# A change to a kernel

A Trainium2 kernel in raw Bass. Each change is traced through the code before it is run; then its result is given, and at the end why.

## The inputs

From the reference program:

~~~python
D_MODEL = 1024
BATCH = 1
SEQ = 128
DEPTH = 2
DEC_BATCH = 1
DEC_SEQ = 512
PAST_LEN = 128
GRID_W = 64
HEAD_DIM = 64
N_HEADS_A = 8
N_KV_A = 2
N_HEADS_B = 8
N_KV_B = 2
A_WIDTH = N_HEADS_A * HEAD_DIM
B_WIDTH = N_HEADS_B * HEAD_DIM
KV_WIDTH_A = N_KV_A * HEAD_DIM
KV_WIDTH_B = N_KV_B * HEAD_DIM
C_WIDTH = 512
C_GROUPS = 4
C_GROUP_DIM = C_WIDTH // C_GROUPS
CHUNK = 128
BLOCK = 128
WINDOW = 128
N_BRANCH = 3
IN_WIDTH = 2 * A_WIDTH + 2 * KV_WIDTH_A + 2 * B_WIDTH + 2 * KV_WIDTH_B + 3 * C_WIDTH
ROPE_BASE = 10000.0
ROPE_FREQS = HEAD_DIM // 4
EPS = 1e-6
NEG_INF = -1e30
DEEPNORM_ALPHA = (2 * DEPTH) ** 0.25
DEEPNORM_BETA = (8 * DEPTH) ** -0.25
kernel_name = 'hybrid_flow_prefix_trunk_step'
_drawn_inputs = setup_inputs
def setup_inputs(seed: int = 0) -> dict:
    key = jax.random.key(seed)
    ks = jax.random.split(key, 32)
    nrm = lambda k, shape, s: jax.random.normal(k, shape, jnp.float32) * s
    D = D_MODEL
    cache_shape = (DEC_BATCH, DEPTH, PAST_LEN, N_KV_A, HEAD_DIM)
    return {
        'x_prompt': nrm(ks[0], (BATCH, SEQ, D), 1.0),
        'x_sample': nrm(ks[1], (DEC_BATCH, DEC_SEQ, D), 1.0),
        'cache_a_k': nrm(ks[2], cache_shape, 1.0),
        'cache_a_v': nrm(ks[3], cache_shape, 1.0),
        'cache_b_k': nrm(ks[4], (DEC_BATCH, DEPTH, PAST_LEN, N_KV_B, HEAD_DIM), 1.0),
        'cache_b_v': nrm(ks[5], (DEC_BATCH, DEPTH, PAST_LEN, N_KV_B, HEAD_DIM), 1.0),
        'c': nrm(ks[6], (DEC_BATCH, D), 1.0),
        'c_ctx': nrm(ks[7], (D,), 1.0),
        'w_mod': nrm(ks[8], (DEPTH, D, 3 * D), D ** -0.5),
        'b_mod': nrm(ks[9], (DEPTH, 3 * D), 0.02),
        'w_in': nrm(ks[10], (DEPTH, D, IN_WIDTH), D ** -0.5),
        'q_norm': 1.0 + nrm(ks[11], (DEPTH, HEAD_DIM), 0.02),
        'k_norm': 1.0 + nrm(ks[12], (DEPTH, HEAD_DIM), 0.02),
        'sink': nrm(ks[13], (DEPTH, N_HEADS_B), 0.5),
        'sgu_g': 1.0 + nrm(ks[14], (DEPTH, C_WIDTH), 0.02),
        'sgu_b': nrm(ks[15], (DEPTH, C_WIDTH), 0.02),
        'w_spatial': nrm(ks[16], (DEPTH, C_GROUPS, CHUNK, CHUNK), CHUNK ** -0.5),
        'b_spatial': nrm(ks[17], (DEPTH, C_GROUPS, CHUNK), 0.02),
        'w_proj_a': nrm(ks[18], (DEPTH, A_WIDTH, D), A_WIDTH ** -0.5 * DEEPNORM_BETA),
        'w_proj_b': nrm(ks[19], (DEPTH, B_WIDTH, D), B_WIDTH ** -0.5 * DEEPNORM_BETA),
        'w_proj_c': nrm(ks[20], (DEPTH, C_WIDTH, D), C_WIDTH ** -0.5 * DEEPNORM_BETA),
        'w_gate': nrm(ks[21], (DEPTH, D, N_BRANCH * D), D ** -0.5),
        'b_gate': nrm(ks[22], (DEPTH, N_BRANCH * D), 0.02),
        'w_out': nrm(ks[23], (DEPTH, D, D), D ** -0.5 * DEEPNORM_BETA),
        'ln_g': 1.0 + nrm(ks[24], (DEPTH, D), 0.02),
        'ln_b': nrm(ks[25], (DEPTH, D), 0.02),
    }
def setup_inputs(seed=0):
    import zlib
    import numpy as np
    out = dict(_drawn_inputs(seed))
    spreads = {}
    factors = {'cache_a_k': 8.0,
     'cache_a_v': 8.0,
     'cache_b_k': 8.0,
     'cache_b_v': 8.0,
     'q_norm': 8.0,
     'k_norm': 9.53,
     'sink': 59.109,
     'sgu_g': 24.467,
     'sgu_b': 24.123,
     'b_spatial': 23.631,
     'b_gate': 8.0}
    for name, (base, spread) in spreads.items():
        noise = np.random.default_rng([zlib.crc32(name.encode()), seed]).standard_normal(out[name].shape)
        drawn = base * np.exp(spread * noise) if base else spread * noise
        out[name] = __import__('jax').numpy.asarray(drawn.astype(out[name].dtype))
    for name, factor in factors.items():
        out[name] = (out[name] * factor).astype(out[name].dtype)
    return out
~~~

## The kernel

This version passes the check below. Parts that the changes do not touch are left out, as marked.

~~~python
from contextlib import ExitStack
import numpy as np
import concourse.bass as bass
from concourse import mybir
P = 128
F32 = mybir.dt.float32
F32R = mybir.dt.float32r
ALU = mybir.AluOpType
ACT = mybir.ActivationFunctionType
AX = mybir.AxisListType
D = 1024
DEPTH = 2
T = 5
TOK = T * P
HALF = TOK // 2
HD = 64
NKV = 2
GRP = 4
KT_D = D // P
BW = 512
KT_B = BW // P
COLS = 256
UK = 4
RAW = 3
RING = 4
EPS = 1e-6
ALPHA = (2 * DEPTH) ** 0.25
NEG = -1e30
CACHE = T
UNIT = 1024
BANKS = 8
IN_GROUPS = {"q_a": (0, 512), "kv_a": (512, 256), "g_a": (768, 512),
             "q_b": (1280, 512), "kv_b": (1792, 256), "g_b": (2048, 512),
             "u_c": (2560, 512), "v_c": (3072, 512), "g_c": (3584, 512)}
QUERY_TILES = (1, 2, 3, 4, 0)
HEADS = NKV * GRP
def key_slots(branch, tile):
    if tile == 0:
        return [(0, None)]
    if branch == "a":
        return [(s, None) for s in (1, 2, 3, 4, CACHE)]
    band = [(s, {-1: "before", 0: None, 1: "after"}[s - tile]) for s in (tile - 1, tile, tile + 1) if 1 <= s < T]
    return band + [(CACHE, None)]
def layer_order():
    order, units, split_units, uses, last_use = [], [], [], {}, {}
    waiting, turned = [], []
    def use(kind, index, rows, col, width):
        mine = []
        nk = UNIT // width
        for k0 in range(0, rows, nk):
            units.append((kind, index, k0, nk, col, width))
            mine.append(len(split_units))
            split_units.append(len(units) - 1)
        return mine
    def evacuate(n):
        ready = turned[:]
        del turned[:]
        for _ in range(min(n, len(waiting))):
            name, t = waiting.pop(0)
            order.append(("in", name, t))
            turned.append((name, t))
        for name, t in ready:
            br = name[-1]
            if name.startswith("kv"):
                order.append(("kt", br, t))
                if t == T - 1:
                    order.append(("kt", br, CACHE))
            if name.startswith("q"):
                order.extend([("qt", br, kv, t) for kv in range(NKV)])
    def dense(name, heavy):
        col, width = IN_GROUPS[name]
        mine = use("in", 0, KT_D, col, width)
        uses[name] = mine
        for n, u in enumerate(mine):
            order.append(("mm", name, n))
            last_use[u] = ("mm", name, n)
            if n == len(mine) - 1:
                evacuate(T)
                waiting.extend((name, t) for t in range(T))
            evacuate(1 if n < len(mine) - 1 else 2 if heavy else T)
    def flush():
        while waiting or turned:
            evacuate(T)
    def attention(br):
        n = HEADS * T
        order.extend([("s", br, 0), ("s", br, 1)])
        for i in range(n + 3):
            if i < n:
                order.append(("pt", br, i))
            if i + 2 < n:
                order.append(("s", br, i + 2))
            if 1 <= i <= n:
                order.append(("pv", br, i - 1))
            if i >= GRP + 1 and (i - 2) % GRP == GRP - 1:
                order.append(("ot", br, (i - 2) // GRP))
    def gates(r):
        for g in range(D // COLS):
            gate = use("gate", 0, KT_D, r * D + g * COLS, COLS)
            proj = use("proj", r, KT_B, g * COLS, COLS)
            for j in (2 * g, 2 * g + 1):
                uses[("z", r, j)] = gate
                uses[("y", r, j)] = proj
            if (r, g) == (2, D // COLS - 1):
                order.extend([("z", r, 2 * g), ("bc", 7 + g), ("z", r, 2 * g + 1)])
                order.extend([("m", j) for j in range(2 * g)])
                order.extend([("y", r, 2 * g), ("y", r, 2 * g + 1)])
            else:
                order.append(("z", r, 2 * g))
                if r == 2 and g:
                    order.append(("bc", 7 + g))
                order.extend([("y", r, 2 * g), ("z", r, 2 * g + 1), ("y", r, 2 * g + 1)])
            for u in gate:
                last_use[u] = ("z", r, 2 * g + 1)
            for u in proj:
                last_use[u] = ("y", r, 2 * g + 1)
            if r == 2:
                order.append(("mod", 8 + g))
    for b in range(8):
        units.extend([("mod", 0, 0, UK, b * COLS, COLS), ("mod", 0, UK, UK, b * COLS, COLS)])
        order.append(("mod", b))
    order.append(("cols",))
    order.extend([("h", j) for j in range(KT_D)])
    for r, br in enumerate("ab"):
        dense("kv_" + br, True)
        dense("q_" + br, True)
        dense("g_" + br, False)
        flush()
        attention(br)
        gates(r)
    for name in ("v_c", "g_c", "u_c"):
        dense(name, False)
    flush()
    for g in range(KT_B):
        order.append(("mix", g))
        if g:
            order.append(("ct", g - 1))
    order.append(("ct", KT_B - 1))
    gates(2)
    order.extend([("m", j) for j in range(KT_D - 2, KT_D)] + [("bc", 11)])
    uses["out0"] = use("out", 0, KT_D, 0, 512)
    uses["out1"] = use("out", 0, KT_D, 512, 512)
    for n, u in enumerate(uses["out0"]):
        order.append(("mm", "out0", n))
        last_use[u] = ("mm", "out0", n)
    order.extend([("out", 0, t) for t in range(T)] + [("out", 1, t) for t in range(T)])
    after = {}
    for n in range(RING, len(split_units)):
        after.setdefault(last_use[n - RING], []).append(n)
    for n, e in enumerate([("cols",), ("cols",), ("h", 3), ("h", 5), ("h", 7)][:RING]):
        after.setdefault(e, []).append(n)
    full = []
    for e in order:
        full.append(e)
        full.extend(("split", n) for n in after.get(e, []))
    return full, units, split_units, uses, last_use
ORDER, UNITS, SPLIT_UNITS, USES, LAST_USE = layer_order()
def bank_plan():
    place, former, count, holder = {}, {}, [0] * BANKS, [None] * BANKS
    taken, busy, clock = [-1] * BANKS, {}, 0
    def take(stage, banks, first=None, hold=False):
        nonlocal clock
        clock += 1
        if first is None:
            options = [b for b in range(0, BANKS, banks) if not any(b + i in busy.values() for i in range(banks))]
            first = min(options, key=lambda b: max(taken[b:b + banks]))
        if hold:
            busy[stage] = first
        place[stage] = (first, count[first])
        count[first] += 1
        former[stage] = sorted({holder[b] for b in range(first, first + banks)} - {None}, key=str)
        for b in range(first, first + banks):
            holder[b] = stage
            taken[b] = clock
    for e in ORDER:
        kind = e[0]
        busy.pop(e, None)
        if kind in ("mod", "bc", "kt", "qt"):
            take(e, 1)
        elif kind in ("cols", "h", "z", "y", "mix", "ct"):
            take(e, 2)
        elif kind == "mm" and e[2] == 0:
            for t in range(T):
                take(("out", 0, t) if e[1] == "out0" else ("in", e[1], t), 1, hold=True)
        elif kind == "out" and e[1] == 1:
            take(e, 1)
        elif kind == "s":
            take(e, 2, 2 * (e[2] % 2))
        elif kind == "ot":
            holder[6 + e[2] % 2] = e
    return place, former
PLACE, FORMER = bank_plan()
def build(nc, a, outs):
    with ExitStack() as ctx:
        def sb(name, shape, dt=F32):
            return ctx.enter_context(nc.sbuf_tensor(name, shape, dt))
        def sem(name):
            return ctx.enter_context(nc.semaphore(name))
        x = sb("x", [P, T, D])
        h_hi, h_lo = sb("h_hi", [P, KT_D, TOK], F32R), sb("h_lo", [P, KT_D, TOK], F32R)
        o_hi, o_lo = sb("o_hi", [P, KT_B, TOK], F32R), sb("o_lo", [P, KT_B, TOK], F32R)
        w_hi, w_lo = sb("w_hi", [P, RING, UNIT], F32R), sb("w_lo", [P, RING, UNIT], F32R)
        raw = sb("raw", [P, RAW, UNIT])
        ident = sb("ident", [P, P])
        ident_r = sb("ident_r", [P, P], F32R)
        mask_r = sb("mask_r", [P, 2, P], F32R)
        pick = sb("pick", [P, 2, P])
        silu_c = sb("silu_c", [P, KT_D, 32])
        c_in = sb("c_in", [P, 2, KT_D])
        rope = sb("rope", [P, T - 1, 2, HD])
        norm = sb("norm", [P, 2, 2, HD])
        table = sb("table", [P, 2, T - 1, 2, HD])
        sink = sb("sink", [P, 2 * GRP])
        b_mod_col = sb("b_mod_col", [P, 2 * KT_D])
        b_gate_col = sb("b_gate_col", [P, 3 * KT_D])
        b_sp_col = sb("b_sp_col", [P, KT_B])
        w_sp_t = sb("w_sp_t", [P, KT_B, P])
        cache_k = sb("cache_k", [P, 2, NKV, 2, HD])
        k_st = sb("k_st", [P, 3, NKV, 2, HD])
        cache_v = sb("cache_v", [P, 2, P])
        ada = sb("ada", [P, 2 * KT_D, 2])
        bn = sb("bn", [P, T, 2, 6])
        mv = sb("mv", [P, T, 2])
        rstd = sb("rstd", [P, T])
        nmr = sb("nmr", [P, T])
        with_eps = sb("with_eps", [P, 8])
        minus_half = sb("minus_half", [P, 8])
        ssq = sb("ssq", [P, 2, HEADS])
        rqk = sb("rqk", [P, 2, HEADS])
        top = sb("top", [P, 2 * GRP])
        neg_top = sb("neg_top", [P, 2 * GRP])
        psums = sb("psums", [P, 2 * GRP])
        psink = sb("psink", [P, 2 * GRP])
        rinv = sb("rinv", [P, 2, GRP])
        at0 = (nc.sbuf_base + 63) // 64 * 64
        MERGE = 20480
        ARENA = 59904
        sb("phase_memory", [P, (MERGE + ARENA + 64) // 4])
        def at(name, offset, shape, dt=F32):
            size = int(np.prod(shape[1:])) * 4
            assert offset + size <= MERGE + ARENA, name
            return nc.alloc_sbuf_tensor_at(name, shape, dt, offset=at0 + offset)
        merge = at("merge", 0, [P, KT_D, TOK])
        xn = at("xn", 0, [P, T, D])
        A0 = MERGE
# ... lines 245 to 272 left out
        ps = ctx.enter_context(nc.psum_tensor("ps", [P, BANKS, 512], F32))
        def slot(b, banks=2):
            return ps[:, b:b + banks, :].rearrange("p b n -> p (b n)")
# ... lines 276 to 315 left out
            def __init__(self, eng, step):
                self.eng, self.step, self.n = eng, step, {}
            def did(self, instruction, semaphore=None):
                s = semaphore or self.step
                instruction.then_inc(s, 1)
                self.n[s.name] = self.n.get(s.name, 0) + 1
                return s, self.n[s.name]
            def count(self, semaphore):
                return self.n.get(semaphore.name, 0)
        def wait_filled(eng, stage):
            s, k = PLACE[stage]
            eng.wait_ge(filled[s], k + 1)
            return s
        def wait_drained(eng, stage):
            s, k = PLACE[stage]
            eng.wait_ge(drained[s], k + 1)
        def raw_at(n):
            return n % RAW, 16 * (n // RAW + 1)
        with nc.Block() as block:
            @block.sync
            def _(sp):
                sp.dma_start(x[:, 0, :], a["x_prompt"][0]).then_inc(loaded, 16)
                for t in range(1, T):
                    sp.dma_start(x[:, t, :], a["x_sample"][0, (t - 1) * P:t * P, :]).then_inc(loaded, 16)
            @block.scalar
            def _(act):
                act.dma_start(c_in[:, 0, :], a["c_ctx"].rearrange("(j p) -> p j", p=P), allow_slow_non_contiguous=True).then_inc(setup, 16)
                act.dma_start(c_in[:, 1, :], a["c"][0].rearrange("(j p) -> p j", p=P), allow_slow_non_contiguous=True).then_inc(setup, 16)
                act.dma_start(rope[:, :, :, :], a["rope"]).then_inc(loaded, 16)
                act.wait_ge(setup, 32)
                act.wait_ge(consts, 1)
                act.activation(silu_c[:, :, 0:2], c_in[:, :, :].rearrange("p s j -> p j s"), ACT.Silu).then_inc(act_step, 1)
                act.wait_ge(act_step, 1)
            @block.gpsimd
            def _(pool):
                mine = [0]
                def step(ins):
                    mine[0] += 1
                    ins.then_inc(consts, 1)
                    pool.wait_ge(consts, mine[0])
                step(pool.memset(silu_c[:, :, :], 0.0))
                step(pool.memset(minus_half[:, :], -0.5))
# ... lines 358 to 371 left out
            def _(dve):
                dve.wait_ge(consts, 16)
                dve.tensor_copy(ident_r[:, :], ident[:, :]).then_inc(dve_step, 1)
                dve.tensor_copy(mask_r[:, :, :].rearrange("p s n -> p (s n)"), hf[:, 0, 0:2 * P]).then_inc(dve_step, 1)
                dve.wait_ge(dve_step, 2)
        with nc.Fori(0, DEPTH) as layer:
# ... lines 378 to 382 left out
            N_UNITS_MAIN = len(UNITS)
            def of_layer(name):
                src = a[name]
                return src[(bass.ds(layer, 1),) + (slice(None),) * (len(src.shape) - 1)]
            def unit_source(kind, index, k0, nk, col, width):
                w = w_of[(kind, index) if kind == "proj" else kind]
                rows = w[bass.ds(layer, 1), k0 * P:(k0 + nk) * P, col:col + width]
                return rows.rearrange("a (k p) n -> p (a k) n", p=P)
            with nc.Block() as block:
                def normalise(act, tally, t):
                    act.wait_ge(nmr_ready, t + 1)
                    tally.did(act.activation(x[:, t, :], x[:, t, :], ACT.Identity, bias=nmr[:, t:t + 1],
                                             scale=rstd[:, t:t + 1]), x_normed)
                def apply_ln_g(dve, did, t):
                    dve.wait_ge(x_normed, t + 1)
                    did(dve.tensor_tensor(x[:, t, :], x[:, t, :], ln_g_bc[:, :], ALU.mult), x_scaled)
                def add_ln_b(pool, did, t):
                    pool.wait_ge(x_scaled, t + 1)
                    did(pool.tensor_tensor(x[:, t, :], x[:, t, :], ln_b_bc[:, :], ALU.add), x_done)
                    if t == T - 1:
                        pool.wait_ge(x_done, T)
                @block.sync
                def _(sp):
                    for n in range(N_UNITS_MAIN):
                        r, full = raw_at(n)
                        if n >= RAW:
                            m = n - RAW
                            kind, _, k0, _, col, _ = UNITS[m]
                            if kind == "mod" and k0 == 0:
                                sp.wait_ge(mod_half, col // COLS + 1)
                            elif kind == "mod":
# ... lines 414 to 419 left out
                def _(pe):
                    tally = Tally(pe, pe_step)
                    def begin(stage):
                        for f in FORMER[stage]:
                            if f[0] == "ot":
                                pe.wait_ge(ot_done, TILE_NO[f[1:]] + 1)
                            else:
                                wait_drained(pe, f)
                        return PLACE[stage][0]
                    def split_product(out, st_hi, st_lo, mv_hi, mv_lo, start, stop):
                        pe.matmul(out, st_hi, mv_hi, start=start, stop=False)
                        pe.matmul(out, st_hi, mv_lo, start=False, stop=False)
                        return pe.matmul(out, st_lo, mv_hi, start=False, stop=stop)
                    def ring(u, k):
                        width = UNITS[SPLIT_UNITS[u]][5]
                        cols = slice(k * width, (k + 1) * width)
                        return w_hi[:, u % RING, cols], w_lo[:, u % RING, cols]
                    def tile_product(stage, u, k_first, ready):
                        _, _, _, nk, _, width = UNITS[SPLIT_UNITS[u]]
                        t, b = stage[2], PLACE[stage][0]
                        for k in range(nk):
                            kk = k_first + k
                            if ready is not None:
                                pe.wait_ge(ready, kk + 1)
                            wh, wl = ring(u, k)
                            tok = slice(t * P, (t + 1) * P)
                            last = split_product(ps[:, b, 0:width], h_hi[:, kk, tok], h_lo[:, kk, tok], wh, wl,
                                                 kk == 0, kk == KT_D - 1)
                        return last
                    def unit_pass(name, n):
                        kind = ("out", 0) if name == "out0" else ("in", name)
                        u = USES[name][n]
                        pe.wait_ge(w_ready, u + 1)
                        ready = {"kv_a": h_ready, "out0": m_ready}.get(name)
                        nk = UNITS[SPLIT_UNITS[u]][3]
                        final = n == len(USES[name]) - 1
                        for t in range(T):
                            stage = kind + (t,)
                            if n == 0:
                                begin(stage)
                            last = tile_product(stage, u, n * nk, ready if t == 0 else None)
                            if final:
                                tally.did(last, filled[PLACE[stage][0]])
                        if not final:
                            tally.did(last, w_used)
                    def channel_rows(stage, act_hi, act_lo, kt):
                        j = stage[2]
                        s = begin(stage)
                        mine = USES[stage]
                        c = (j % 2) * P
                        for k in range(kt):
                            if j % 2 == 0 and k % UK == 0:
                                pe.wait_ge(w_ready, mine[k // UK] + 1)
                            wh, wl = ring(mine[k // UK], k % UK)
                            for part, (w, acts) in enumerate(((wh, act_hi), (wh, act_lo), (wl, act_hi))):
                                for half in range(2):
                                    last = pe.matmul(ps[:, s + half, 0:HALF], w[:, c:c + P],
                                                     acts[:, k, half * HALF:(half + 1) * HALF],
                                                     start=k == 0 and part == 0, stop=k == kt - 1 and part == 2)
                        tally.did(last, filled[s])
                    for e in ORDER:
                        kind = e[0]
                        if kind == "mod" and e[1] < 8:
                            s = begin(e)
                            for half in range(2):
# ... lines 485 to 523 left out
                        elif kind == "h":
# ... lines 525 to 530 left out
                            tally.did(last, filled[s])
                        elif kind == "mm":
                            unit_pass(*e[1:])
                        elif kind == "kt":
# ... lines 535 to 555 left out
                        elif kind == "s":
# ... lines 557 to 564 left out
                            for col, width, src in key_runs(keys):
                                masks = [(n, m) for n, (_, m) in enumerate(keys) if m and col <= n * P < col + width]
                                pe.matmul(slot(s)[:, col:col + width], q, k_hi[:, kv, src:src + width],
                                          start=True, stop=False)
                                last = pe.matmul(slot(s)[:, col:col + width], q, k_lo[:, kv, src:src + width],
                                                 start=False, stop=not masks)
                                for n, m in masks:
                                    last = pe.matmul(slot(s)[:, n * P:(n + 1) * P], ident_r[:, :],
# ... lines 573 to 575 left out
                        elif kind == "pt":
                            _, br, i = e
                            keys = key_slots(br, QUERY_TILES[i // HEADS])
                            wait_drained(pe, ("s", br, i))
                            na, nb = PT_COUNT[(br, i)]
                            if na:
                                pe.wait_ge(pt_a, na)
                            if nb:
                                pe.wait_ge(pt_b, nb)
                            first = pt_split(len(keys))
                            for n in range(len(keys)):
                                bank, col = (4, n) if n < first else (5, n - first)
                                last = pe.transpose(ps[:, bank, col * P:(col + 1) * P],
                                                    prob[:, i % 2, n * P:(n + 1) * P], ident[:, :])
                            tally.did(last, p_turned)
                        elif kind == "pv":
                            _, br, i = e
                            hh, kv = i % GRP, i % HEADS // GRP
                            keys = key_slots(br, QUERY_TILES[i // HEADS])
                            na, nb = PT_COUNT[(br, i)]
                            pe.wait_ge(pt_a, na + 1)
                            if len(keys) > pt_split(len(keys)):
                                pe.wait_ge(pt_b, nb + 1)
                            o = TILE_NO[(br, i // GRP)]
                            if hh == 0 and o >= 2:
                                pe.wait_ge(ot_done, o - 1)
                            for n, (ks, _) in enumerate(keys):
                                v = cache_v[:, "ab".index(br), kv * HD:(kv + 1) * HD] if ks == CACHE \
                                    else vals[:, ks, kv * HD:(kv + 1) * HD]
                                last = pe.matmul(ps[:, 6 + o % 2, hh * HD:(hh + 1) * HD], prob_t[:, i % 2, n, :], v,
                                                 start=n == 0, stop=n == len(keys) - 1)
                            tally.did(last, o_full)
                        elif kind == "ot":
                            o = TILE_NO[e[1:]]
                            pe.wait_ge(og_ready, o + 1)
                            for c in range(2):
                                last = pe.transpose(ps[:, 6 + o % 2, c * P:(c + 1) * P],
                                                    og[:, o % 2, c * P:(c + 1) * P], ident[:, :])
                            tally.did(last, ot_full)
                        elif kind == "z":
                            channel_rows(e, h_hi, h_lo, KT_D)
                        elif kind == "y":
                            if e[2] == 0:
                                if e[1] < 2:
                                    pe.wait_ge(ot_done, TILE_NO[("ab"[e[1]], NKV * T - 1)] + 1)
                                else:
                                    for g in range(KT_B):
                                        wait_drained(pe, ("ct", g))
                            channel_rows(e, o_hi, o_lo, KT_B)
                        elif kind == "mix":
                            g = e[1]
                            s = begin(e)
                            pe.wait_ge(vn_ready, T)
                            pe.matmul(slot(s)[:, 0:4 * P], w_sp_t[:, g, :], vn[:, 0:4, g * P:(g + 1) * P],
                                      start=True, stop=True)
                            last = pe.matmul(slot(s)[:, 4 * P:TOK], w_sp_t[:, g, :], vn[:, 4, g * P:(g + 1) * P],
                                             start=True, stop=True)
                            tally.did(last, filled[s])
                        elif kind == "ct":
                            g = e[1]
                            s = begin(e)
                            wait_drained(pe, ("mix", g))
                            for t in range(T):
                                last = pe.transpose(slot(s)[:, t * P:(t + 1) * P], ug[:, t, g * P:(g + 1) * P],
                                                    ident[:, :])
                            tally.did(last, filled[s])
                        elif kind == "out" and e[1] == 1:
                            begin(e)
                            for n, u in enumerate(USES["out1"]):
                                if e[2] == 0:
                                    pe.wait_ge(w_ready, u + 1)
                                last = tile_product(e, u, n * UNITS[SPLIT_UNITS[u]][3], None)
                            tally.did(last, filled[PLACE[e][0]])
                @block.scalar
                def _(act):
                    tally = Tally(act, act_step)
                    def load(sm, dst, src, by_element=False):
                        act.dma_start(dst, src, allow_slow_non_contiguous=by_element).then_inc(sm, 16)
                    load(params, b_mod_col[:, :], of_layer("b_mod")[:, 0:2 * D].rearrange("a (j p) -> p (a j)", p=P), True)
                    load(wsp_ready, wsp_in[:, :, :], of_layer("w_spatial").rearrange("a g p q -> p (a g) q"))
                    for n, name in enumerate(("q_norm", "k_norm")):
                        row = of_layer(name)
                        load(params, norm[:, n, 0, :], row.to_broadcast([P, HD]))
                        load(params, norm[:, n, 1, 0:HD // 2], row[:, HD // 2:HD].to_broadcast([P, HD // 2]))
                        load(params, norm[:, n, 1, HD // 2:HD], row[:, 0:HD // 2].to_broadcast([P, HD // 2]))
                    load(params, sink[:, :], of_layer("sink").to_broadcast([P, 2 * GRP]))
                    for n, br in enumerate("ab"):
                        keys = a[f"cache_{br}_k"][0, bass.ds(layer, 1)].rearrange("a p h d -> p (a h) d")
                        vs = a[f"cache_{br}_v"][0, bass.ds(layer, 1)].rearrange("a p h d -> p (a h d)")
                        for dup in range(2):
                            load(params, cache_k[:, n, :, dup, :], keys)
                        load(params, cache_v[:, n, :], vs)
                    load(params, b_gate_col[:, :], of_layer("b_gate").rearrange("a (j p) -> p (a j)", p=P), True)
                    load(params, b_sp_col[:, :], of_layer("b_spatial").rearrange("a g p -> p (a g)"), True)
                    def split_hi(n):
                        m = SPLIT_UNITS[n]
                        r, full = raw_at(m)
                        act.wait_ge(raw_full[r], full)
                        if n >= RING:
                            last = LAST_USE[n - RING]
                            if last in W_USED_NO:
                                act.wait_ge(w_used, W_USED_NO[last])
                            elif last[0] == "mm":
                                wait_filled(act, ("out", 0, T - 1) if last[1] == "out0" else ("in", last[1], T - 1))
                            else:
                                wait_filled(act, last)
                        tally.did(act.activation(w_hi[:, n % RING, :], raw[:, r, :], ACT.Copy), hi_made)
                    pt_b_done = 0
                    for e in ORDER:
                        kind = e[0]
                        if kind == "split":
                            split_hi(e[1])
                        elif kind == "mod" and e[1] >= 8:
                            g = e[1] - 8
                            if g < 3:
                                wait_filled(act, e)
                                for half in range(2):
                                    load(modg_in, mod_raw[:, half, :, :],
                                         unit_source("mod", 0, half * UK, UK, (9 + g) * COLS, COLS))
                        elif kind == "h":
                            wait_drained(act, e)
                            tally.did(act.activation(h_hi[:, e[1], :], hf[:, e[1] % 2, :], ACT.Copy), hh_ready)
                        elif kind == "in":
                            _, name, t = e
                            if name in ("kv_a", "q_a"):
                                s = wait_filled(act, e)
                                n = SQ_NO[e]
                                if n >= 2:
                                    act.wait_ge(staged, SQ_STAGED[n - 2])
                                w = P if name == "kv_a" else BW
                                tally.did(act.activation(square[:, n % 2, 0:w], ps[:, s, 0:w], ACT.Square), sq_ready)
                            elif name in ("g_a", "g_b", "g_c"):
                                s = wait_filled(act, e)
                                dst = ug if name == "g_c" else gate_br
                                tally.did(act.activation(dst[:, t, :], ps[:, s, :], ACT.Silu), drained[s])
                            elif name == "v_c":
                                s = wait_filled(act, e)
                                if t == 0:
                                    load(late, sgu_g[:, :], of_layer("sgu_g").to_broadcast([P, BW]))
                                    load(late, sgu_b[:, :], of_layer("sgu_b").to_broadcast([P, BW]))
                                tally.did(act.activation(vn[:, t, :], ps[:, s, :], ACT.Copy), drained[s])
                        elif kind == "kt":
                            s = wait_filled(act, e)
                            _, br, t = e
                            tally.did(act.activation(k_hi[:, :, t * P:(t + 1) * P],
                                                     ps[:, s, 0:2 * P].rearrange("p (v n) -> p v n", v=NKV), ACT.Copy),
                                      t_hi)
                            if t == CACHE:
                                act.wait_ge(staged, STAGED[("k", br, 0)])
                                load(state_out, outs[f"state_{br}_k"][0, bass.ds(layer, 1)].rearrange("a p h d -> p (a h) d"),
                                     k_st[:, 0, :, 0, :])
                                load(state_out, outs[f"state_{br}_v"][0, bass.ds(layer, 1)].rearrange("a p h d -> p (a h d)"),
                                     vals[:, 0, :])
                        elif kind == "qt":
                            s = wait_filled(act, e)
                            _, br, kv, t = e
                            scale = 1.0 if br == "a" else HD ** -0.5
                            tally.did(act.activation(q_t[0:HD, kv * GRP:(kv + 1) * GRP, t * P:(t + 1) * P],
                                                     ps[0:HD, s, :].rearrange("p (h n) -> p h n", h=GRP),
                                                     ACT.Copy, scale=scale), t_hi)
                        elif kind == "s":
                            _, br, i = e
                            n = len(key_slots(br, QUERY_TILES[i // HEADS])) * P
                            u = UNIT_NO[(br, i)]
                            s = wait_filled(act, e)
                            act.wait_ge(nm_ready, u + 1)
                            if i >= 2:
                                act.wait_ge(p_turned, u - 1)
                            c = u % 8
                            tally.did(act.activation(prob[:, i % 2, 0:n], slot(s)[:, 0:n], ACT.Exp,
                                                     bias=neg_top[:, c:c + 1], accum_out=psums[:, c:c + 1]), drained[s])
                            if br == "b":
                                head = i % HEADS
                                tally.did(act.activation(psink[:, c:c + 1], sink[:, head:head + 1], ACT.Exp,
                                                         bias=neg_top[:, c:c + 1]), sink_exp)
                        elif kind == "pt":
                            _, br, i = e
                            nk = len(key_slots(br, QUERY_TILES[i // HEADS]))
                            first = pt_split(nk)
                            if nk > first:
                                u = UNIT_NO[(br, i)]
                                act.wait_ge(p_turned, u + 1)
                                if i >= 2:
                                    act.wait_ge(o_full, u - 1)
                                tally.did(act.activation(prob_t[:, i % 2, first:nk, :].rearrange("p k n -> p (k n)"),
                                                         ps[:, 5, 0:(nk - first) * P], ACT.Copy), pt_b)
                        elif kind == "ot":
                            _, br, j = e
                            o = TILE_NO[(br, j)]
                            t, kv = QUERY_TILES[j // NKV], j % NKV
                            act.wait_ge(ot_full, o + 1)
                            tally.did(act.activation(o_hi[:, 2 * kv:2 * kv + 2, t * P:(t + 1) * P],
                                                     ps[:, 6 + o % 2, 0:2 * P].rearrange("p (c n) -> p c n", c=2), ACT.Copy),
                                      t_hi)
                        elif kind == "z":
                            _, r, j = e
                            s = wait_filled(act, e)
                            n = r * KT_D + j
                            if n >= 2:
                                wait_drained(act, ("y", (n - 2) // KT_D, (n - 2) % KT_D))
                            tally.did(act.activation(sg[:, j % 2, :].rearrange("p (b n) -> p b n", b=2),
                                                     ps[:, s:s + 2, 0:HALF], ACT.Sigmoid,
                                                     bias=b_gate_col[:, n:n + 1]), drained[s])
                            if r == 2 and j == 0:
                                for half in range(2):
                                    load(modg_in, mod_raw[:, half, :, :], unit_source("mod", 0, half * UK, UK, 8 * COLS, COLS))
# ... lines 782 to 788 left out
                        elif kind == "m":
# ... lines 790 to 793 left out
                            tally.did(act.activation(h_hi[:, j, :], merge[:, j, :], ACT.Copy), m_hi)
                        elif kind == "out" and e[1] == 1:
                            if e[2] >= 1:
                                normalise(act, tally, e[2] - 1)
# ... lines 798 to 800 left out
                def _(dve):
# ... lines 802 to 805 left out
                    def after(token):
                        dve.wait_ge(*token)
                    def ask_rstd(instruction):
                        return did(instruction, var_ready)
                    def await_rstd():
                        rstds[0] += 1
                        dve.wait_ge(rstd_ready, rstds[0])
                    def moments(t, halves):
                        for n, src in enumerate(halves):
                            tok = did(dve.bn_stats(bn[:, t, n, :], src))
                        after(tok)
                        return dve.bn_aggr(mv[:, t, :], bn[:, t, 0:len(halves), :])
                    def drain(instruction, stage):
                        did(instruction, drained[PLACE[stage][0]])
                        wait_drained(dve, stage)
# ... lines 821 to 837 left out
                    def queries_or_keys(e, br, is_key):
# ... lines 839 to 842 left out
                        if br == "a":
                            dve.wait_ge(sq_ready, SQ_NO[e] + 1)
                        if is_key and br == "b" and t == 0:
                            dve.wait_ge(state_out, 32)
                            for j in (KT_D - 2, KT_D - 1):
# ... lines 848 to 851 left out
                        else:
                            dst = q_st[:, t % 3, :].rearrange("p (h d) -> p h d", h=heads)
                        if is_key and t >= 3:
                            wait_filled(dve, ("kt", br, t - 2))
                        if not is_key and t >= 3:
                            wait_filled(dve, ("qt", br, NKV - 1, t - 3))
                        stage = e
# ... lines 859 to 903 left out
                    for e in ORDER:
# ... lines 905 to 979 left out
                        elif kind == "s":
                            _, br, i = e
                            n = len(key_slots(br, QUERY_TILES[i // HEADS])) * P
                            u = UNIT_NO[(br, i)]
                            c = u % 8
# ... lines 985 to 992 left out
                        elif kind == "pt":
                            _, br, i = e
                            first = pt_split(len(key_slots(br, QUERY_TILES[i // HEADS])))
                            u = UNIT_NO[(br, i)]
                            dve.wait_ge(p_turned, u + 1)
                            if i >= 2:
                                dve.wait_ge(o_full, u - 1)
                            did(dve.tensor_copy(prob_t[:, i % 2, 0:first, :].rearrange("p k n -> p (k n)"),
                                                ps[:, 4, 0:first * P]), pt_a)
                        elif kind == "pv" and e[2] % GRP == GRP - 1:
                            _, br, i = e
                            u = UNIT_NO[(br, i)]
# ... lines 1005 to 1065 left out
                        elif kind == "out":
# ... lines 1067 to 1071 left out
                            drain(dve.tensor_tensor(scaled[:, n % 2, :], ps[:, s, :],
                                                    gate_bc[:, min(t, 1), cols], ALU.mult), e)
                            tok = did(dve.scalar_tensor_tensor(x[:, t, cols], x[:, t, cols], ALPHA, scaled[:, n % 2, :],
                                                               ALU.mult, ALU.add))
# ... lines 1076 to 1086 left out
                def _(pool):
# ... lines 1088 to 1090 left out
                    def root(out, src, eps):
                        asked[0] += 1
                        pool.wait_ge(var_ready, asked[0])
                        n = out.shape[-1]
                        pool.wait_ge(*did(pool.tensor_scalar(with_eps[:, 0:n], src, eps, None, ALU.add)))
                        did(pool.tensor_tensor(out, with_eps[:, 0:n], minus_half[:, 0:n], ALU.pow), rstd_ready)
                    root(rstd[:, :], rstd[:, :], EPS)
                    for e in ORDER:
                        kind = e[0]
                        if kind == "split":
# ... lines 1101 to 1103 left out
                            did(pool.tensor_tensor(w_lo[:, n % RING, :], raw[:, r, :], w_hi[:, n % RING, :],
                                                   ALU.subtract), w_ready)
                        elif kind == "in" and e in SQ_NO:
                            heads = NKV if e[1] == "kv_a" else HEADS
                            c = SQ_NO[e] % 2
                            root(rqk[:, c, 0:heads], ssq[:, c, 0:heads], HD * EPS)
                        elif kind == "in" and e[1:] == ("v_c", T - 1):
                            root(rstd[:, :], rstd[:, :], EPS)
                        elif kind == "y" and e[1] >= 1:
                            _, r, j = e
                            wait_drained(pool, e)
                            did(pool.tensor_tensor(merge[:, j, :], merge[:, j, :], gy[:, j % 2, :], ALU.add), merged)
                        elif kind == "out" and e[1] == 1:
                            t = e[2]
                            root(rstd[:, t:t + 1], mv[:, t, 1:2], EPS)
# ... lines 1119 to 1123 left out
            def _(sp):
                sp.dma_start(outs["y_prompt"][0], x[:, 0, :]).then_inc(final, 16)
                for t in range(1, T):
                    sp.dma_start(outs["y_sample"][0, (t - 1) * P:t * P, :], x[:, t, :]).then_inc(final, 16)
                sp.wait_ge(final, 16 * T)
def k_buffer(t):
    return 0 if t == 0 else 1 + (t - 1) % 2
def pt_split(n):
    return {1: 1, 3: 2, 4: 2, 5: 3}[n]
def key_runs(keys):
    runs = []
    for n, (s, _) in enumerate(keys):
        if runs and runs[-1][2] + runs[-1][1] == s * P and runs[-1][1] < 512:
            runs[-1][1] += P
        else:
            runs.append([n * P, P, s * P])
    return runs
def numbers():
    staged, sq, sq_staged, t_hi, unit, tile, pt, w_used, before = {}, {}, [], {}, {}, {}, {}, {}, {}
    n_a = n_b = 0
    latest = {}
    for e in ORDER:
        if e[0] == "in" and e[1][0] in "kq":
            _, name, t = e
            staged[(name[0], name[-1], t)] = len(staged) + 1
            if name[-1] == "a":
                sq[e] = len(sq)
                sq_staged.append(len(staged))
        elif e[0] == "mm":
            if e[2] < len(USES[e[1]]) - 1:
                w_used[e] = len(w_used) + 1
        elif e[0] == "s":
            if e[2] == 0:
                before[e[1]] = sorted(set(latest.values()), key=str)
            unit[e[1:]] = len(unit)
            if e[2] % GRP == 0:
                tile[(e[1], e[2] // GRP)] = len(tile)
        elif e[0] == "pt":
            pt[e[1:]] = (n_a, n_b)
            nk = len(key_slots(e[1], QUERY_TILES[e[2] // HEADS]))
            n_a += 1
            n_b += nk > pt_split(nk)
        if e[0] in ("kt", "qt", "ct", "ot"):
            t_hi[e] = len(t_hi) + 1
        if e in PLACE:
            latest[PLACE[e][0]] = e
    return staged, sq, sq_staged, t_hi, unit, tile, pt, w_used, before
STAGED, SQ_NO, SQ_STAGED, T_HI_NO, UNIT_NO, TILE_NO, PT_COUNT, W_USED_NO, FORMER_OF_ATTENTION = numbers()
SINK_FIRST = UNIT_NO[("b", 0)]
PARAM_LOADS = 1 + 6 + 1 + 6 + 2
_INS = ['x_prompt', 'x_sample', 'cache_a_k', 'cache_a_v', 'cache_b_k', 'cache_b_v', 'c', 'c_ctx', 'w_mod', 'b_mod',
        'w_in', 'q_norm', 'k_norm', 'sink', 'sgu_g', 'sgu_b', 'w_spatial', 'b_spatial', 'w_proj_a', 'w_proj_b',
        'w_proj_c', 'w_gate', 'b_gate', 'w_out', 'ln_g', 'ln_b']
_OUTS = {"y_prompt": (1, P, D), "y_sample": (1, 4 * P, D), "state_a_k": (1, DEPTH, P, NKV, HD),
         "state_a_v": (1, DEPTH, P, NKV, HD), "state_b_k": (1, DEPTH, P, NKV, HD), "state_b_v": (1, DEPTH, P, NKV, HD)}
def rope_constants():
    grid_w, freqs, n = 64, HD // 4, 4 * P
    row = np.repeat(np.arange(n // grid_w, dtype=np.float32), grid_w)
    col = np.tile(np.arange(grid_w, dtype=np.float32), n // grid_w)
    inv = np.power(np.float32(10000.0), -np.arange(freqs, dtype=np.float32) / np.float32(freqs))
    ang = np.concatenate([row[:, None] * inv, col[:, None] * inv], axis=-1)
    c, s = np.cos(ang), np.sin(ang)
    both = np.stack([np.concatenate([c, c], -1), np.concatenate([-s, s], -1)], axis=1)
    return np.ascontiguousarray(both.reshape(4, P, 2, HD).transpose(1, 0, 2, 3)).astype(np.float32)
def kernel(**inputs):
# ... lines 1189 to 1193 left out
    for name in _INS:
        v = np.ascontiguousarray(inputs[name])
        arrays[f"in_{name}"] = v
        args[name] = nc.dram_tensor(f"in_{name}", v.shape, mybir.dt.from_np(v.dtype), kind="ExternalInput").ap()
    arrays["rope_table"] = rope_constants()
    args["rope"] = nc.dram_tensor("rope_table", (P, T - 1, 2, HD), F32, kind="ExternalInput").ap()
    for name, shape in _OUTS.items():
        outs[name] = nc.dram_tensor(name, shape, F32, kind="ExternalOutput").ap()
# ... lines 1202 to 1205 left out
~~~

## The check

Each version is built for the chip and then run in the instruction-level simulator with its race detector on. The run must end, and the outputs must be finite and agree with the reference within bounds. A version can fail by a data race, a semaphore race, a deadlock, NaN or inf, wrong values, a read of memory that it has not written, or a refusal by the build. The simulator fills memory that was never written with NaN and refuses most reads of bytes that still belong to an earlier tile.

## Change 1, to the kernel above

~~~diff
--- before.py
+++ after.py
@@ -53,13 +53,13 @@
             split_units.append(len(units) - 1)
         return mine
     def evacuate(n):
-        ready = turned[:]
-        del turned[:]
         for _ in range(min(n, len(waiting))):
             name, t = waiting.pop(0)
             order.append(("in", name, t))
             turned.append((name, t))
-        for name, t in ready:
+    def turn(n):
+        for _ in range(min(n, len(turned))):
+            name, t = turned.pop(0)
             br = name[-1]
             if name.startswith("kv"):
                 order.append(("kt", br, t))
@@ -72,15 +72,19 @@
         mine = use("in", 0, KT_D, col, width)
         uses[name] = mine
         for n, u in enumerate(mine):
+            evacuate(3 if n == 0 else 1)
             order.append(("mm", name, n))
-            last_use[u] = ("mm", name, n)
-            if n == len(mine) - 1:
-                evacuate(T)
-                waiting.extend((name, t) for t in range(T))
-            evacuate(1 if n < len(mine) - 1 else 2 if heavy else T)
+            last_use[u] = ("mm", name, n) if u != mine[-1] else ("in", name, 1)
+            turn(2 if n == 1 else 1)
+        waiting.extend((name, t) for t in range(T))
+        if not heavy:
+            turn(T)
+            evacuate(T)
+            turned.clear()
     def flush():
         while waiting or turned:
-            evacuate(T)
+            evacuate(1)
+            turn(1)
     def attention(br):
         n = HEADS * T
         order.extend([("s", br, 0), ("s", br, 1)])
@@ -141,7 +145,7 @@
     uses["out1"] = use("out", 0, KT_D, 512, 512)
     for n, u in enumerate(uses["out0"]):
         order.append(("mm", "out0", n))
-        last_use[u] = ("mm", "out0", n)
+        last_use[u] = ("mm", "out0", n) if u != uses["out0"][-1] else ("out", 0, 1)
     order.extend([("out", 0, t) for t in range(T)] + [("out", 1, t) for t in range(T)])
     after = {}
     for n in range(RING, len(split_units)):
@@ -675,8 +679,8 @@
                             last = LAST_USE[n - RING]
                             if last in W_USED_NO:
                                 act.wait_ge(w_used, W_USED_NO[last])
-                            elif last[0] == "mm":
-                                wait_filled(act, ("out", 0, T - 1) if last[1] == "out0" else ("in", last[1], T - 1))
+                            elif last[0] in ("in", "out") and last[1] != 1:
+                                wait_filled(act, last[:2] + (T - 1,))
                             else:
                                 wait_filled(act, last)
                         tally.did(act.activation(w_hi[:, n % RING, :], raw[:, r, :], ACT.Copy), hi_made)
~~~

### Trace

1. The hunks, in the diff's order.
 - `evacuate(n)` now emits only `("in", name, t)` entries and appends to `turned`. A new `turn(n)` emits `kt`/`qt` entries from `turned`. Both alter ORDER, and so PLACE and FORMER.
 - `dense`: `evacuate(3 if n == 0 else 1)` stands before each mm, and `turn(2 if n == 1 else 1)` after it. The last unit's `last_use` becomes `("in", name, 1)`. Light groups are emptied at once.
 - `flush` alternates `evacuate(1)` and `turn(1)`.
 - `last_use` of out0's last unit becomes `("out", 0, 1)`.
 - `split_hi`: `in`/`out` keys wait on `filled` of tile T-1. This touches the w_hi/w_lo ring.

2. The new order is run by hand. A 512-wide group has nk = 2 and 4 units; a 256-wide group has nk = 4 and 2 units.
 - kv_a: mm 0, mm 1, then five tiles waiting.
 - q_a n=0: in kv_a 0, 1, 2; mm q_a 0; kt 0.
 - q_a n=1: in kv_a 3; mm q_a 1; kt 1, kt 2.
 - q_a n=2: in kv_a 4; mm q_a 2; kt 3.
 - q_a n=3: mm q_a 3; kt 4, kt CACHE.
 - g_a: in q_a 0, 1, 2; mm g_a 0; qt tile 0 (two kv); in q_a 3; mm g_a 1; qt tiles 1, 2; in q_a 4; mm g_a 2; qt tile 3; mm g_a 3; qt tile 4; in g_a 0..4.
 
 `turned.clear()` drops only entries of the light groups (g, v_c, u_c), which produce no turn. No kt or qt is lost.

3. Can a split come out of order, given that `w_ready` is a count? Splits 0, 1 follow cols, 2 follows h3 and 3 follows h5. Split 4 follows mm kv_a 0, 5 follows in kv_a 1, 6 to 8 follow mm q_a 0 to 2, and 9 follows in q_a 1. Each `("in", name, 1)` stands before the next group's mm 0, so the order stays 4, 5, 6, 7, 8, 9. At the end, `("out", 0, 1)` carries the split for out1's fourth unit, after the three behind mm out0 0 to 2. Counts agree.

4. Is a ring slot overwritten early? Split 5 reuses slot 1, last read by mm kv_a 1. `act.wait_ge` goes through `wait_filled(act, last[:2] + (T - 1,))`, which is `("in", "kv_a", 4)`. That increment sits on the last matmul of the final unit, and matmuls complete in program order, as the Trainium skill's TensorE page states. For out0 the key is `("out", 0, 4)`. The test `last[1] != 1` lets both through. The slot is safe.

5. Does the bank plan still find room? Clocks: mod 0..7 take banks 0..7 (1 to 8). cols takes 0-1 (9). h0..h7 take pairs 2, 4, 6, 0, 2, 4, 6, 0 (10 to 17). At mm kv_a 0 the oldest single banks are 2, 3 (14), 4, 5 (15), then 6 and 7 (16). Tiles 0..4 therefore get banks 2, 3, 4, 5, 6 with clocks 18..22.
 At mm q_a 0 the entries in kv_a 0, 1, 2 have been popped, so `busy` holds 5 and 6. Six banks are free: 7 (16), 0 and 1 (17), 2 (18), 3 (19), 4 (20). Tiles 0..4 of q_a get 7, 0, 1, 2, 3 with clocks 23..27. One bank is left, so `min` does not meet an empty list.
 kt 0 takes bank 4 (28), former in kv_a 2.

6. Which bank does kt 1 get? In kv_a 3 pops bank 5, so the free ones are 4 (clock 28) and 5 (clock 21). `min(options, key=...)` picks 5. `holder[5]` is `("in", "kv_a", 3)`, hence FORMER[("kt", "a", 1)] = [("in", "kv_a", 3)]. PE must then wait for `drained[5]` of that stage before transposing tile 1. PE's kt lines are left out, but `begin(stage)` is what uses this table, and every printed branch with a planned bank calls it.

7. Who drains in kv_a 3, and after what? ACT's branch for kv_a only squares and increments `sq_ready`, not `drained`. The draining belongs to DVE's `queries_or_keys`. It prints `if is_key and t >= 3: wait_filled(dve, ("kt", br, t - 2))`. For t = 3 this waits for kt 1 to be filled, since `k_buffer(3)` = 1 + 2 % 2 = 1 equals `k_buffer(1)`. `stage = e` comes only afterwards, and `drain(instruction, stage)` needs a stage; the lines with the staging arithmetic are left out. The destination k_st buffer is what the wait protects, and the PSUM read that drains bank 5 likely follows the wait.

8. Could `wait_filled` for kt 1 be met by another fill? It waits on `filled[5]` for kt 1's own count, one above that of in kv_a 3. The earlier fills of bank 5 stop at the kv_a 3 value, and q_a took banks 7, 0, 1, 2, 3. Only PE's kt 1 raises it. The cycle is:
 - DVE, in kv_a 3: waits `filled[5]` from kt 1, and has not drained bank 5.
 - PE, kt 1: waits `drained[5]` from in kv_a 3, so it does not fill.
 
 No timing opens it; both queues run in program order.

9. Did the former order avoid this? After kv_a's final mm it emitted in 0, in 1; after mm q_a 0 it emitted in 2, then kt 0 and kt 1; after mm q_a 1 it emitted in 3. There kt 1 stood before in 3, so bank 5 was still busy and could not be kt 1's bank. The new order puts in 3 ahead of kt 1.

10. Does anything stop earlier? Before that point ACT runs squares 0, 1, split 5, square 2, split 6. Split 6 waits `w_used` of mm q_a 0. mm q_a 0 needs banks 7, 0, 1, 2, 3, whose formers are h stages and in kv_a 0, 1. DVE drains those without any kt wait, because t < 3. PE reaches kt 0 (former in kv_a 2, also t < 3), then mm q_a 1 with split unit 3 made early. So execution does reach kt 1.

11. Are the queries caught as well? For q, t = 3 waits qt of tile 0, which stands before in q_a 3; t = 4 waits qt of tile 1, which stands before in q_a 4. No cycle there. The kv_b group has the same entry order, with in kv_b 3 ahead of kt 1, but it is not reached.

12. Weighing: ring reuse, split order and bank room hold. The mutual wait of DVE and PE over bank 5 at kv_a tile 3 is met in the first layer on every schedule. The remaining doubt is in the left-out lines of `queries_or_keys` and of PE's kt branch. The forecast is a hang.

Verdict before the run: it deadlocks (chance of passing: 4 in 100).

### Result

The version deadlocked.

~~~text
DeadlockException: Deadlock detected!
simulate(): machine quiescent with 19 timeline(s) still parked — deadlock:
  core 0 I-1089: parked on SemWait { wait: SyncWait { sync_type: semaphore, id: 126, ant_name: Some("drained5"), wait_mode: sem_ge_imm, wait_value: Some(2), wait_reg: None }, receive_overhead_ns: 12 }
  core 0 I-422: parked on SemWait { wait: SyncWait { sync_type: semaphore, id: 112, ant_name: Some("w_ready"), wait_mode: sem_ge_imm, wait_value: Some(8), wait_reg: None }, receive_overhead_ns: 0 }
  core 0 I-5941: parked on SemWait { wait: SyncWait { sync_type: semaphore, id: 118, ant_name: Some("filled5"), wait_mode: sem_ge_imm, wait_value: Some(3), wait_reg: None }, receive_overhead_ns: 8 }
  core 0 I-7163: parked on SemWait { wait: SyncWait { sync_type: semaphore, id: 118, ant_name: Some("filled5"), wait_mode: sem_ge_imm, wait_value: Some(3), wait_reg: None }, receive_overhead_ns: 11 }
  core 0 I-8531: parked on SemWait { wait: SyncWait { sync_type: semaphore, id: 130, ant_name: Some("var_ready"), wait_mode: sem_ge_imm, wait_value: Some(5), wait_reg: None }, receive_overhead_ns: 35 }
[cut]
~~~

## Trying a fix

Steps 6 to 8 found this: `drained5` at 2 is PE's kt 1 waiting for in kv_a 3, and `filled5` at 3 is kt 1's own fill. `turn(2 if n == 1 else 1)` sets it off. A repair must emit kt 1 before in 3; moving the double turn to n = 0 does so.

~~~diff
--- before.py
+++ after.py
@@ -76,5 +76,5 @@
             order.append(("mm", name, n))
             last_use[u] = ("mm", name, n) if u != mine[-1] else ("in", name, 1)
-            turn(2 if n == 1 else 1)
+            turn(2 if n == 0 else 1)
         waiting.extend((name, t) for t in range(T))
         if not heavy:
~~~

After mm q_a 0 come kt 0 and kt 1, then in 3; kt 2 still precedes in 4, so DVE's buffer waits point backwards, for kv_b too. The turns still total five. Bank room is the new risk: seven banks are held, so kt 0 and kt 1 share bank 4 in sequence, and kt 1 waits for kt 0's drain. The former order did likewise. Left-out lines leave a small doubt about shifted placements. Chance of passing: 88 in 100.

The patched version passed the check.

The run confirms the patched program ends with right values in the simulator; it was not run on a chip. The patch cures the cycle and, by the same line, the same order in kv_b. It gives up tile 3's place ahead of kt 1, and also puts qt tile 1 ahead of in q 3. "A repair must emit kt 1 before in 3" is too strong: `bank_plan` giving kt 1 bank 4 would also break this cycle.

## Why change 1 failed

In-order queues must not wait on each other's later work. The rule comes from the code's waits: DVE's tile 3 needs kt 1 filled, so kt 1 may not depend on tile 3's drain. Before the change, and again in the patched version, kt 1 stood ahead of in kv_a 3. Bank 5 was still in `busy` then, so the plan could not give it to kt 1. A chip would hang on the same semaphores (not run).

The trace in hindsight. The forecast was right. Steps 6 to 8 decided it, and they hold: the clocks 21 and 28 and the bank's counts come out the same when recounted.

Step 6 rested on PE's left-out kt lines calling `begin`, and step 7 on left-out lines of `queries_or_keys` draining after the wait. The message bears both out. Step 11's remark on kv_b was not tested by the failing run, which stopped earlier; the patched version passed with kt 1 ahead of in 3 in both groups.

To carry over. When a change reorders a schedule from which PSUM banks are also planned, recompute the bank of every stage from the first moved one on, since one move can shift later choices, and check that the engine draining a stage's former holder does not first wait, directly or through another engine, for that stage itself.
